# A change to a kernel

A Trainium2 kernel in Tile. Each change is traced through the code before it is run; then its result is given, and at the end why.

## The inputs

From the reference program:

~~~python
D_MODEL = 1024
BATCH = 1
SEQ = 512
DEPTH = 1
D_POOL = D_MODEL // 2
POOL_WINDOWS = (2, 4, 8, 16)
N_POOL_GROUPS = len(POOL_WINDOWS)
POOL_GROUP_DIM = D_POOL // N_POOL_GROUPS
V_HEAD_DIM = 64
N_HEADS = (D_MODEL // 2) // V_HEAD_DIM
D_ATTN = N_HEADS * V_HEAD_DIM
D_MIX = D_POOL + D_ATTN
QK_NOPE_DIM = 64
QK_ROPE_DIM = 32
QK_DIM = QK_NOPE_DIM + QK_ROPE_DIM
Q_LORA_RANK = D_MODEL // 4
KV_LORA_RANK = D_MODEL // 8
ROPE_THETA = 10000.0
Q_BLOCK = 128
D_IN_PROJ = D_POOL + Q_LORA_RANK + KV_LORA_RANK + QK_ROPE_DIM
N_EXPERTS = 32
TOP_K = 4
D_EXPERT = D_MODEL
SWIGLU_ALPHA = 1.702
SWIGLU_LIMIT = 7.0
MOE_BLOCK = 128
RMS_EPS = 1e-6
kernel_name = 'hymba_pool_mla_moe_block'
_drawn_inputs = setup_inputs
def setup_inputs(seed: int = 0) -> dict:
    key = jax.random.key(seed)
    ks = jax.random.split(key, 24)
    L, D, E, F = DEPTH, D_MODEL, N_EXPERTS, D_EXPERT
    nrm = lambda k, shape, fan_in: jax.random.normal(k, shape, jnp.float32) * (fan_in ** -0.5)
    gain = lambda k, shape: 1.0 + 0.05 * jax.random.normal(k, shape, jnp.float32)
    small = lambda k, shape: 0.01 * jax.random.normal(k, shape, jnp.float32)
    x = jax.random.normal(ks[0], (BATCH, SEQ, D), jnp.float32)
    positions = jnp.broadcast_to(jnp.arange(SEQ, dtype=jnp.int32), (BATCH, SEQ))
    return {
        'x': x,
        'positions': positions,
        'g_attn_norm': gain(ks[1], (L, D)),
        'w_in': nrm(ks[2], (L, D, D_IN_PROJ), D),
        'w_pool': nrm(ks[3], (L, N_POOL_GROUPS, POOL_GROUP_DIM, POOL_GROUP_DIM), POOL_GROUP_DIM),
        'b_pool': small(ks[4], (L, N_POOL_GROUPS, POOL_GROUP_DIM)),
        'pool_scale': gain(ks[5], (L, D_POOL)),
        'g_q_a': gain(ks[6], (L, Q_LORA_RANK)),
        'w_q_b': nrm(ks[7], (L, Q_LORA_RANK, N_HEADS * QK_DIM), Q_LORA_RANK),
        'g_kv_a': gain(ks[8], (L, KV_LORA_RANK)),
        'w_kv_b': nrm(ks[9], (L, KV_LORA_RANK, N_HEADS * (QK_NOPE_DIM + V_HEAD_DIM)), KV_LORA_RANK),
        'g_out_pool': gain(ks[10], (L, D_POOL)),
        'g_out_attn': gain(ks[11], (L, D_ATTN)),
        'w_out': nrm(ks[12], (L, D_MIX, D), D_MIX),
        'g_ffn_norm': gain(ks[13], (L, D)),
        'w_router': nrm(ks[14], (L, D, E), D),
        'b_router': small(ks[15], (L, E)),
        'w_gate_up': nrm(ks[16], (L, E, D, 2 * F), D),
        'b_gate_up': small(ks[17], (L, E, 2 * F)),
        'w_down': nrm(ks[18], (L, E, F, D), F),
        'b_down': small(ks[19], (L, E, D)),
        'g_final': gain(ks[20], (D,)),
    }
def setup_inputs(seed=0):
    import zlib
    import numpy as np
    out = dict(_drawn_inputs(seed))
    spreads = {}
    factors = {'b_gate_up': 8.0, 'b_down': 8.0}
    for name, (base, spread) in spreads.items():
        noise = np.random.default_rng([zlib.crc32(name.encode()), seed]).standard_normal(out[name].shape)
        drawn = base * np.exp(spread * noise) if base else spread * noise
        out[name] = __import__('jax').numpy.asarray(drawn.astype(out[name].dtype))
    for name, factor in factors.items():
        out[name] = (out[name] * factor).astype(out[name].dtype)
    return out
~~~

## The kernel

This version passes the check below. Parts that the changes do not touch are left out, as marked.

~~~python
# ... lines 1 to 4 stand in the diff
import concourse.tile as tile
from concourse import mybir
from concourse._compat import with_exitstack
from concourse.masks import make_identity
F32 = mybir.dt.float32
F32R = mybir.dt.float32r
BF16 = mybir.dt.bfloat16
F16 = mybir.dt.float16
# ... lines 13 to 17 left out
PSUM = bass.MemoryType.PSUM
DRAM = bass.MemoryType.DRAM
P = 128
T = 512
NT = 4
D = 1024
KD = 8
H = 8
E = 32
EPS = 1e-6
WINDOWS = (2, 4, 8, 16)
NRING = 2
NRINGB = 2
BOOST = float(1 << 20)
# ... lines 32 to 42 stand in the diff
XKV = ("SVSV", "SSSS")
NRAW = 4
NPR = 7
LAGN = 5
C_ATTN, C_FFN, C_QA, C_KVA, C_BPOOL, C_PSC, C_OPOOL, C_OATTN, C_INV, C_SGN, C_E, C_KEY = 0, 8, 16, 18, 19, 23, 27, 31, 35, 36, 37, 38
NVEC = 39
def rsqrt(nc, pool, out, ms, tag, eng=None):
# ... lines 50 to 57 left out
    for _ in range(3):
# ... lines 59 to 65 left out
def rsqrt_col(nc, pool, out, ms, tag):
# ... lines 67 to 72 left out
    for _ in range(3):
        v.scalar_tensor_tensor(t, out, m2, out, op0=ALU.mult, op1=ALU.mult)
        v.scalar_tensor_tensor(out, t, 1.5, out, op0=ALU.add, op1=ALU.mult)
def mm3(nc, out, shi, slo, mhi, mlo, first, last):
    nc.tensor.matmul(out, lhsT=shi, rhs=mhi, start=first, stop=False)
    nc.tensor.matmul(out, lhsT=shi, rhs=mlo, start=False, stop=False)
    nc.tensor.matmul(out, lhsT=slo, rhs=mhi, start=False, stop=last)
@with_exitstack
def block_kernel(ctx: ExitStack, tc: tile.TileContext, xT, x, pos, vecs, w_in, w_pool, w_qb, w_kvb, w_out,
                 w_router, b_router, w_gate_up, b_gate_up, w_down, b_down, g_final, ranks, out, dbg=None):
    nc = tc.nc
    V, S, G, PE = nc.vector, nc.scalar, nc.gpsimd, nc.tensor
    dma = nc.sync.dma_start
    cst = ctx.enter_context(tc.tile_pool(name="cst", bufs=1))
    ring = ctx.enter_context(tc.tile_pool(name="ring", bufs=NRING))
    qk = ctx.enter_context(tc.tile_pool(name="qk", bufs=4))
    hbp = ctx.enter_context(tc.tile_pool(name="hbp", bufs=2))
# ... lines 90 to 105 left out
    pools = {"ps": phase_p.enter_context(tc.tile_pool(name="ps", bufs=1, space=PSUM))}
    wv = phase_a.enter_context(tc.tile_pool(name="wv", bufs=1))
    wa = phase_a.enter_context(tc.tile_pool(name="wa", bufs=1))
    wk = phase_a.enter_context(tc.tile_pool(name="wk", bufs=1))
    def scr(name, dt=F32, n=T):
        return wk.tile([P, n], dt, tag="scr", bufs=NSCR, name=name)
    def pt(name, tag="ps", bufs=7):
        return pools["ps"].tile([P, T], F32, tag=tag, bufs=bufs, name=name)
    negmask = wk.tile([P, P], BF16, name="negmask")
    G.memset(negmask, 0.0)
    G.affine_select(out=negmask, in_=negmask, compare_op=ALU.is_ge, fill=-1e30, base=0,
                    pattern=[[-1, P]], channel_multiplier=1)
# ... lines 118 to 121 left out
    G.affine_select(out=triu, in_=triu, compare_op=ALU.is_gt, fill=0.0, base=0, pattern=[[1, P]],
                    channel_multiplier=-1)
    iota_s = cst.tile([P, P], F32, name="iota_s")
    G.iota(iota_s, pattern=[[1, P]], base=1, channel_multiplier=0, allow_small_or_imprecise_dtypes=True)
    iota_p1 = cst.tile([P, 1], F32, name="iota_p1")
    G.iota(iota_p1, pattern=[[0, 1]], base=1, channel_multiplier=1, allow_small_or_imprecise_dtypes=True)
# ... lines 128 to 130 left out
    G.iota(keyadd, pattern=[[-1, E]], base=E - 1, channel_multiplier=0, allow_small_or_imprecise_dtypes=True)
    G.memset(keyadd[:, 0:1], BOOST)
    wraw = {}
    def load_w(key, src):
        wraw[key] = wk.tile([P, T], F32, tag="wraw", bufs=NRAW, name="wraw")
        dma(wraw[key], src)
    def split_w(key, scale=None):
        raw = wraw.pop(key)
        hi = wk.tile([P, T], F32R, tag="whi", bufs=4, name="whi")
        lo = wk.tile([P, T], F32R, tag="wlo", bufs=4, name="wlo")
# ... lines 141 to 151 left out
    for k in range(KD):
        xt_raw.append(wk.tile([P, T], F32, tag="pr", bufs=NPR, name="xtraw"))
# ... lines 154 to 160 left out
    for hf in range(2):
# ... lines 162 to 174 left out
    V.tensor_tensor(wr, wr, gs.unsqueeze(2).to_broadcast([P, KD, E]), op=ALU.mult)
# ... lines 176 to 180 left out
    V.tensor_scalar(ang, ang, col(C_INV), None, op0=ALU.mult)
    MAGIC = 12582912.0
    V.tensor_scalar(rnd, ang, float(1.0 / (2 * np.pi)), MAGIC, op0=ALU.mult, op1=ALU.add)
    V.tensor_scalar(rnd, rnd, MAGIC, None, op0=ALU.subtract)
# ... lines 185 to 191 left out
    V.tensor_scalar(ang, ang, col(C_SGN), None, op0=ALU.mult)
# ... lines 193 to 199 left out
    hTs = {p: [qk.tile([P, 4, T], F32R, tag="slot", name=f"hT{p}") for _ in range(2)] for p in "hl"}
# ... lines 201 to 205 left out
    def col_sums(c0, sq, first=True, last=True):
# ... lines 207 to 219 left out
    def in_proj(grp, hooks):
        for k in range(KD):
# ... lines 222 to 224 left out
            hi, lo = split_w(("in", grp, k), col(C_ATTN + k))
# ... lines 226 to 235 left out
            junk = hbp.tile([P, D], F32, tag="hb", name="junk")
# ... lines 237 to 266 left out
        G.tensor_tensor(sqs[1], sqs[1], sqs[2], op=ALU.add)
# ... lines 268 to 288 left out
    PAD = 16
# ... lines 290 to 296 left out
    for g, w in enumerate(WINDOWS):
        cur, step, lo_ = us[g], 1, 1
        while step < w:
            nxt = scr("win", F32, PAD + T)
# ... lines 301 to 308 left out
    kTs, qTs = ([qk.tile([P, 4, T], F32, tag="slot", name=name) for _ in range(2)] for name in ("kT", "qT"))
    kT, qT = ([v[h // 4][:, h % 4] for h in range(H)] for v in (kTs, qTs))
    vt = wv.tile([P, NT, T], F32, name="vt")
    hi, lo = split_w(("kv", 0))
# ... lines 313 to 320 left out
    for hf in range(2):
        pq = [pt("pq") for _ in range(4)]
        for k in range(2):
            hi, lo = split_w(("q", hf, k))
# ... lines 325 to 329 left out
    hi, lo = split_w(("kv", 1))
# ... lines 331 to 337 left out
    def scores(h, qt):
        L = (qt + 1) * P
        s_ = pt("s")
# ... lines 341 to 353 left out
    def flip(h, qt):
        if qt == 0:
            prts[h] = hbp.tile([P, NT, T], F32, tag="hb", name="prT")
        L = (qt + 1) * P
        pr, _ = probs.pop((h, qt))
# ... lines 359 to 391 left out
    def mixer(g, dh, dl):
        pm = pt("pm")
# ... lines 394 to 417 left out
    def out_proj(z, c, tt):
        cs = slice(c * T, (c + 1) * T)
# ... lines 420 to 432 left out
    parts = {}
# ... lines 434 to 445 left out
    bias = cst.tile([96, 2 * D], BF16, name="bias")
    def bias_parts(c):
        cs = slice(c * T, (c + 1) * T)
# ... lines 449 to 455 left out
        G.tensor_tensor(braw, braw, bt, op=ALU.subtract)
# ... lines 457 to 474 left out
    for _ in fill:
# ... lines 476 to 484 left out
    hb = [hbp.tile([P, NT, D], F16, tag="hb", name=f"hb{i}") for i in range(2)]
# ... lines 486 to 498 left out
    def row_parts(t):
        for c in range(2):
            cs = slice(c * T, (c + 1) * T)
# ... lines 502 to 538 left out
        (V.tensor_copy if XKV[c][t] == "V" else S.copy)(xk, tp)
    def places(out_, m, tt=range(NT)):
# ... lines 541 to 565 left out
    def first_tiles():
        rows = wk.tile([2 * E, P], F32, name="lrows")
# ... lines 568 to 574 left out
        yield from first_rows(range(2))
    def run(g):
        for _ in g:
            pass
# ... lines 579 to 581 left out
    pools["ps"] = phase_p.enter_context(tc.tile_pool(name="ps2", bufs=1, space=PSUM, reuse_waits="tile"))
    for b in range(2):
        rows0[b] = pt("rows0", "rows", 2)
# ... lines 585 to 587 left out
    todo = [flip_rows(0, 0), flip_rows(0, 1), first_logits(0)]
    for t in range(2, NT):
        todo += [flip_rows(0, t), last_logits(0, t)]
    for t in range(NT):
        for _ in out_proj(1, 1, [t]):
            for _ in range(FILL1):
                while todo and next(todo[0], 0) == 0:
                    todo.pop(0)
# ... lines 596 to 598 left out
        todo.append(flip_rows(1, t))
        if t == 1:
            todo.append(first_logits(1))
        elif t > 1:
            todo.append(last_logits(1, t))
        if t == FT:
            todo.append(first_tiles())
    for g in todo:
# ... lines 607 to 612 left out
        run(first_rows([t]))
    phase_a.close()
    sp = ctx.enter_context(tc.tile_pool(name="sp", bufs=4, reuse_waits="tile"))
# ... lines 616 to 652 stand in the diff
        for t in range(NT):
            if big(r):
                V.tensor_scalar(oh[:, t, :], iota_s, src[:, t:t + 1], None, op0=ALU.is_equal)
            else:
                V.tensor_scalar(oh[:, t, :].rearrange("p (a b) -> p a b", a=2),
                                iota_s[:, 0:64].unsqueeze(1).to_broadcast([P, 2, 64]), src[:, t:t + 1], None,
                                op0=ALU.is_equal)
        onehot[r] = oh
# ... lines 661 to 667 stand in the diff
            V.tensor_scalar(idx, slots[r][:, 5:6], 0.0, None, op0=ALU.max)
        else:
# ... lines 670 to 676 stand in the diff
    def gather(r):
        if big(r):
            hi = mo.tile([P, KD, P], F32R, tag="xgh", bufs=1, name="xgh")
            lo = mo.tile([P, KD, P], F32R, tag="xgl", bufs=1, name="xgl")
            xg[r] = hi, lo
            def split_rows(d, v):
                g = gs[:, d:d + 1]
                S.activation(hi[:, d, :], v, AF.Copy, scale=g)
                V.scalar_tensor_tensor(lo[:, d, :], v, g, hi[:, d, :].bitcast(F32), op0=ALU.mult, op1=ALU.subtract)
        else:
            xs = mo.tile([P, KD, P], F32, tag="xgs", bufs=2, name="xgs")
            xg[r] = xs[:, :, 0:64]
            if mate(r) is not None:
                xg[mate(r)] = xs[:, :, 64:P]
        if r == 0:
            for d in range(KD):
                split_rows(d, rows0[d // 4][:, d % 4 * P:(d % 4 + 1) * P])
            return
        xr = rows.pop(r)
        for b in range(2):
            pb = bank("m")
            for i in range(4):
                d = 4 * b + i
                PE.transpose(pb[:, i * P:(i + 1) * P], xr[:, d * P:(d + 1) * P], ident)
            v = pb.rearrange("p (a b) -> p a b", b=P)
            if big(r):
                for i in range(4):
                    split_rows(4 * b + i, v[:, i, :])
            else:
                V.tensor_tensor(xs[:, 4 * b:4 * b + 4, :], v, gs[:, 4 * b:4 * b + 4].unsqueeze(2).to_broadcast([P, 4, P]),
                                op=ALU.mult)
            yield
    def slot_info(r, ax=None):
        ax = aux[:, :, r, :] if ax is None else ax
        oh = onehot.pop(r)
# ... lines 712 to 718 stand in the diff
        slots[r] = sl
    def split(src, eng):
        hi = sp.tile([P, D], F32R, tag="mhi", name="mhi")
        lo = sp.tile([P, D], F32R, tag="mlo", name="mlo")
# ... lines 723 to 768 stand in the diff
        u = mo.tile([P, T], F32, tag="au", bufs=2, name="au")
        if gbias is not None:
            V.tensor_tensor(g, gb, gbias, op=ALU.add)
            V.tensor_tensor(u, ub, ubias, op=ALU.add)
            gb, ub = g, u
        V.tensor_scalar(g, gb, 7.0, None, op0=ALU.min)
        S.activation(sg, g, AF.Sigmoid, scale=1.702)
        V.tensor_scalar(u, ub, 7.0, -7.0, op0=ALU.min, op1=ALU.max)
# ... lines 777 to 791 stand in the diff
                yield
            tp = bank("m")
            for j in range(4):
                PE.transpose(tp[:, j * P:(j + 1) * P], u[:, j * P:(j + 1) * P], ident)
            if big(r):
                v = tp.rearrange("p (a b) -> p a b", b=P)
                S.copy(hi[:, 4 * c:4 * c + 4, :], v)
                V.tensor_tensor(lo[:, 4 * c:4 * c + 4, :], v, hi[:, 4 * c:4 * c + 4, :].bitcast(F32),
# ... lines 800 to 839 stand in the diff
                scat["s"] = [mo.tile([P, T], F32R, tag=f"ss{c}", bufs=1, name=f"ss{c}") for c in range(2)]
            yh, yl = yb["s"]
            places = [(slice(64 * q, 64 * q + 64), q ^ par) for q in range(2)]
            for ps_, c in places:
                V.tensor_scalar(scat["s"][c][ps_, :], iota_t[ps_, :], slots[r][ps_, 5:6], None, op0=ALU.is_equal)
            for ps_, c in places:
                S.activation(yh[ps_, c], db[ps_, :], AF.Copy, scale=slots[r][ps_, 6:7])
            for ps_, c in places:
                V.scalar_tensor_tensor(yl[ps_, c], db[ps_, :], slots[r][ps_, 6:7], yh[ps_, c].bitcast(F32),
                                       op0=ALU.mult, op1=ALU.subtract)
    def down_last(r, gf):
        at = actT.pop(r)
        yh = mo.tile([P, 2, T], F32R, tag="ybh", bufs=1, name="ybh")
        yl = mo.tile([P, 2, T], F32R, tag="ybl", bufs=1, name="ybl")
        sc = mo.tile([P, T], F32R, tag="sc", bufs=1, name="sc")
        V.tensor_scalar(sc, iota_t, slots[r][:, 5:6], None, op0=ALU.is_equal)
# ... lines 856 to 870 stand in the diff
            for t in range(NT):
                for i, v in enumerate((yh, yl)):
                    PE.matmul(pb[t], lhsT=sc[:, t * P:(t + 1) * P], rhs=v[:, c], start=False, stop=(i == 1))
                V.tensor_tensor(y[:, t, cs], y[:, t, cs], pb[t], op=ALU.add)
# ... lines 875 to 880 stand in the diff
            pb = bank("m")
            todo = [(gT[:, ts], bd[:, cs])] if with_bias else []
            todo += [(sc[:, ts], v) for c_, sc, vs in parts if c_ == c for v in vs]
            for i, (a, b) in enumerate(todo):
                PE.matmul(pb, lhsT=a, rhs=b, start=(i == 0), stop=(i == len(todo) - 1))
            V.tensor_tensor(y[:, t, cs], y[:, t, cs], pb, op=ALU.add)
            if after is not None:
                after(t, c)
            yield
    def spread(gf):
        for c in range(2):
            cs = slice(c * T, (c + 1) * T)
            pb = bank("m")
            PE.matmul(pb, lhsT=ones[0:1, :], rhs=gf[0:1, cs], start=True, stop=True)
            S.copy(gf[:, cs], pb)
    def final_norm(gf):
# ... lines 897 to 899 left out
        o = [sp.tile([P, D], F32, tag="mhi", name="o") for _ in range(NT)]
        def half(t, c):
            cs = slice(c * T, (c + 1) * T)
            yt = y[:, t, cs]
            junk = sp.tile([P, T], F32, tag="mlo", name="junk")
            S.activation(junk, yt, AF.Square, accum_out=sf[:, t, c:c + 1])
            ts = slice(t, t + 1)
            if c == 0:
                G.tensor_tensor(o[t][:, cs], yt, gf[:, cs], op=ALU.mult)
                V.tensor_scalar(mf[:, ts], sf[:, t, 0:1], 1.0 / D, EPS, op0=ALU.mult, op1=ALU.add)
                return
            V.scalar_tensor_tensor(mf[:, ts], sf[:, t, 1:2], 1.0 / D, mf[:, ts], op0=ALU.mult, op1=ALU.add)
            a, b = FN[t]
            if b == t + 1:
# ... lines 914 to 917 left out
                for q in range(a, b):
                    V.scalar_tensor_tensor(o[q][:, cs], y[:, q, cs], rf[:, q:q + 1], gf[:, cs], op0=ALU.mult,
                                           op1=ALU.mult)
                    S.activation(o[q][:, 0:T], o[q][:, 0:T], AF.Copy, scale=rf[:, q:q + 1])
# ... lines 922 to 925 left out
    G.iota(iota_t, pattern=[[1, T]], base=0, channel_multiplier=0, allow_small_or_imprecise_dtypes=True)
    onehot[0] = oh0
    for _ in gather(0):
        pass
    phase_p.close()
    pools["pm"] = ctx.enter_context(tc.tile_pool(name="pm", bufs=1, space=PSUM, reuse_waits="tile"))
# ... lines 932 to 961 left out
    V.tensor_reduce(den, ex, axis=AX.X, op=ALU.add)
    V.reciprocal(den, den)
    V.tensor_tensor(ex, ex, den.unsqueeze(2).to_broadcast([P, NT, 4]), op=ALU.mult)
    V.tensor_tensor(eq, eq, ex.rearrange("p t j -> p (t j)").unsqueeze(2).to_broadcast([P, NT * 4, E]), op=ALU.mult)
    V.tensor_reduce(pg[:, :, 1, :], eq.rearrange("p (t j) e -> p t e j", j=4), axis=AX.X, op=ALU.add)
    if dbg and "pg" in dbg:
        dma(dbg["pg"].rearrange("(t p) a e -> p t a e", p=P), pg)
    bd = mo.tile([96, D], F32R, tag="ysh", bufs=1, name="bd")
    bdraw = [mo.tile([96, T], F32, tag=tag, bufs=n, name="bdraw") for tag, n in (("xgs", 2), ("ats", 1))]
    def bias_down():
        for c in range(2):
            cs = slice(c * T, (c + 1) * T)
            S.copy(bd[:, cs], bdraw[c])
            G.tensor_tensor(bd[32:64, cs], bdraw[c][32:64, :], bd[32:64, cs].bitcast(F32), op=ALU.subtract)
    m4b = mo.tile([P, E], BF16, name="m4b")
    eid = mo.tile([1, E], I32, name="eid")
# ... lines 978 to 983 left out
    def ordering():
# ... lines 985 to 990 left out
        V.tensor_scalar(gt, keyr, keyc, None, op0=ALU.is_gt)
        V.tensor_reduce(rank, gt, axis=AX.X, op=ALU.add)
        m4 = rp.tile([P, E], F32, name="m4")
        V.tensor_scalar(m4, posrank, rank, None, op0=ALU.is_equal)
        mblk = rp.tile([2 * E, 2 * E], F32, name="mblk")
        G.memset(mblk, 0.0)
        V.tensor_copy(mblk[0:E, 0:E], m4[0:E, :])
        V.tensor_copy(mblk[E:2 * E, E:2 * E], m4[E:2 * E, :])
        V.tensor_copy(m4b, m4)
# ... lines 1000 to 1002 left out
        V.tensor_tensor(g3[:, :, 2, :], pg[:, :, 1, :], g3[:, :, 0, :].bitcast(F32), op=ALU.subtract)
        yield
# ... lines 1005 to 1017 stand in the diff
        pgv = pgo[:, 0:NT * 2 * E].rearrange("p (t a e) -> p t a e", t=NT, a=2)
        V.tensor_copy(posm, pgv[:, :, 0, :])
        ga = rp.tile([P, NT, E], F32, name="ga")
        V.tensor_scalar(ga, pgv[:, :, 1, :], SCALE, None, op0=ALU.mult)
        yield
        for c in range(2):
            S.dma_start(bdraw[c], b_down[:, c * T:(c + 1) * T].unsqueeze(0).to_broadcast([3, E, T]))
        for t in range(NT):
            G.memset(aux[:, t, :, 0], float(t * P))
        V.tensor_copy(aux[:, :, :, 1], iota_p1.unsqueeze(2).to_broadcast([P, NT, E]))
        V.tensor_copy(aux[:, :, :, 2], ga)
        V.tensor_tensor(aux[:, :, :, 3], ga, aux[:, :, :, 2], op=ALU.subtract)
        yield
        gp = bank("m")
        for t in range(NT):
            PE.transpose(gp[0:96, t * P:(t + 1) * P], g3[:, t].rearrange("p a e -> p (a e)").bitcast(F32), ident)
        S.copy(gT, gp[0:96, :])
        yield
        bias_down()
        capc = rp.tile([P, 1], F32, name="capc")
        V.tensor_scalar(capc, rank, float(NBIG), 64.0, op0=ALU.is_lt, op1=ALU.mult)
        V.tensor_scalar(capc, capc, 64.0, None, op0=ALU.add)
        over = rp.tile([P, 1], F32, name="over")
        V.tensor_tensor(over, cn[:, E:E + 1], capc, op=ALU.subtract)
        nblk = rp.tile([P, 1], F32, name="nblk")
        nb4 = rp.tile([P, 4], F32, name="nb4")
        V.tensor_scalar(nb4, iota_t[:, 0:T].rearrange("p (a b) -> p a b", b=P)[:, :, 0], over, None, op0=ALU.is_lt)
        V.tensor_reduce(nblk, nb4, axis=AX.X, op=ALU.add)
# ... lines 1046 to 1052 stand in the diff
        V.tensor_copy(st[:, 0:1], stp[0:E, 0:1])
        V.tensor_tensor(st[:, 1:2], st[:, 0:1], nblk[0:E], op=ALU.add)
        V.scalar_tensor_tensor(st[:, 2:3], st[:, 0:1], -float(P), capc[0:E], op0=ALU.mult, op1=ALU.add)
        V.tensor_copy(nov, stp[0:1, 1:2])
# ... lines 1057 to 1061 left out
        G.memset(movb, 0.0)
# ... lines 1063 to 1065 left out
        V.tensor_copy(sbc, st[:, 2:3].to_broadcast([E, P]))
        yield
        ovp = bank("m")
# ... lines 1069 to 1075 stand in the diff
        V.scalar_tensor_tensor(obase, iota_t[:, 0:E], float(P), ovs[:, 0:E], op0=ALU.mult, op1=ALU.add)
        ove_s = rp.tile([1, E], I32, name="ove_s")
        V.tensor_copy(ove_s, ovs[0:1, E:2 * E])
        ovl = mo.tile([P, E, NT, 2], F32, tag="ats", bufs=1, name="ovl")
        ovv = ovp[:, 0:NT * 2 * E].rearrange("p (t a e) -> p e t a", t=NT, a=2)
        V.tensor_tensor(ovl[:, :, :, 0], ovv[:, :, :, 0], obase.unsqueeze(2).to_broadcast([P, E, NT]),
                        op=ALU.subtract)
# ... lines 1083 to 1093 stand in the diff
        yield from g
    groups = {}
    for r in range(1, E):
        if big(r):
            groups[r] = [r]
        elif KINDS[:r].count("S") % 2 == 0:
            groups[r] = [r] + [q for q in (mate(r),) if q is not None]
    def arrive(r):
        for q in groups[r]:
            select(q)
# ... lines 1104 to 1184 stand in the diff
        e1 = mo.tile([1, 1], I32, name="e1")
        dma(e1, ove[0:1, bass.ds(i, 1)])
# ... lines 1187 to 1193 stand in the diff
        ax = mo.tile([P, NT, 4], F16, name="ax")
        V.tensor_copy(ax[:, :, 0:2], aux[:, :, 0, 0:2])
        gr = mo.tile([P, NT], F32, name="gr")
        V.tensor_scalar(gr, ovc[:, :, 1], SCALE, None, op0=ALU.mult)
        V.tensor_copy(ax[:, :, 2], gr)
        V.tensor_tensor(ax[:, :, 3], gr, ax[:, :, 2], op=ALU.subtract)
        select("o", ovc)
        slot_info("o", ax)
# ... lines 1202 to 1212 stand in the diff
        for _ in combine(["o"], after=final_norm(gf)):
            pass
def position_ranks():
    b, n, r = 0, NBIG, []
    for k in KINDS:
        r.append(b if k == "B" else n)
        b, n = (b + 1, n) if k == "B" else (b, n + 1)
    return np.array(r, np.float32)
def layout(i):
# ... lines 1222 to 1240 left out
    return dict(xT=f(x.T), x=f(x), pos=f(i["positions"]), vecs=f(vecs), w_in=f(w_in),
# ... lines 1242 to 1244 left out
                b_down=f(i["b_down"][0]), g_final=f(i["g_final"][None, :]),
                ranks=f(position_ranks()[None, :]))
def kernel(**inputs):
    import concourse.bacc as bacc
    from concourse.bass_utils import run_bass_kernel_spmd
    nc = bacc.Bacc("TRN2", target_bir_lowering=False, num_devices=1)
    arrays, args = {}, {}
    for name, a in layout({k: np.asarray(v) for k, v in inputs.items()}).items():
# ... lines 1253 to 1259 left out
~~~

## The check

Each version is built for the chip and then run in the instruction-level simulator with its race detector on. The run must end, and the outputs must be finite and agree with the reference within bounds. A version can fail by a data race, a semaphore race, a deadlock, NaN or inf, wrong values, a read of memory that it has not written, or a refusal by the build. The simulator fills memory that was never written with NaN and refuses most reads of bytes that still belong to an earlier tile. Tile gives a tile its slot at its first write; tiles of one tag take their slots in the order in which the code first writes them, while other ready work may be reordered; a deadlock over slots is found when the kernel is built.

## Change 1, to the kernel above

~~~diff
--- before.py
+++ after.py
@@ -1,4 +1,3 @@
-import itertools
 from contextlib import ExitStack
 import numpy as np
 import concourse.bass as bass
@@ -32,11 +31,11 @@
 SCALE = 1024.0
 KINDS = "BSSS" + "BS" * 12 + "SSSS"
 NBIG = KINDS.count("B")
-assert len(KINDS) == 32 and KINDS[0] == "B" and "BB" not in KINDS and KINDS.endswith("SS") and NBIG % 2 == 1
+assert len(KINDS) == 32 and KINDS[0] == "B" and KINDS.endswith("SS") and NBIG % 2 == 1
 NSCR = 8
 PNORM = 4
 FILLG = 3
-NPRE = 3
+GAPX, GAPY, GAPEND = 5, 2, 3
 FILL1 = 2
 FT = 3
 FN = ((0, 1), (1, 3), (1, 3), (3, 4))
@@ -616,37 +615,47 @@
     mo = ctx.enter_context(tc.tile_pool(name="mo", bufs=1, reuse_waits="tile"))
     ringb = ctx.enter_context(tc.tile_pool(name="ringb", bufs=NRINGB, reuse_waits="tile"))
     def bank(tag):
-        return pools["pm"].tile([P, T], F32, tag=tag, bufs={"gu": 6, "m": 2}[tag], name=tag)
+        return pools["pm"].tile([P, T], F32, tag=tag, bufs={"x": 4, "y": 2, "m": 2}[tag], name=tag)
     nslot = [0]
+    nring = NRING + 4 + NRINGB + 1
+    pair = []
     def slot():
-        i = nslot[0] % (NRING + 4 + NRINGB)
+        i = nslot[0] % nring
         nslot[0] += 1
+        if i == nring - 1:
+            if not pair:
+                pair.append(hbp.tile([P, 2, D], F32, tag="hb", name="xr"))
+            return hbp.tile([P, 2 * D], F32, tag="hb", name="slot")
         return (ring if i < NRING else qk if i < NRING + 4 else ringb).tile([P, 2 * D], F32, tag="slot", name="slot")
     wslots = {}
-    def load_gate_up(r, w):
-        for k in range(KD):
+    def load_gate_up(r, w, ks=range(KD)):
+        for k in ks:
             wslots[r, "gu", k] = slot()
             dma(wslots[r, "gu", k], w[k * P:(k + 1) * P, :])
-    def load_down(r, w, halves=False):
-        n = 4 if halves else 2
-        for c in range(2 if halves else 1):
-            for k in range(KD // n):
-                v = slot().rearrange("p (a d) -> p a d", a=n)
-                cs = slice(c * T, (c + 1) * T) if halves else slice(0, D)
-                dma(v, w[n * k * P:n * (k + 1) * P, cs].rearrange("(a p) d -> p a d", p=P))
-                for a in range(n):
-                    wslots[r, "dn", n * k + a, c] = v[:, a, :]
+    def load_down(r, w, js=range(KD // 2)):
+        for j in js:
+            v = slot()
+            dma(v.rearrange("p (a d) -> p a d", a=2), w[2 * j * P:2 * (j + 1) * P, :].rearrange("(a p) d -> p a d", p=P))
+            wslots[r, "dn", j] = v
+    def load_down_last(r, w, j):
+        c, k = j // 2, j % 2
+        v = slot().rearrange("p (a d) -> p a d", a=4)
+        dma(v, w[4 * k * P:4 * (k + 1) * P, c * T:(c + 1) * T].rearrange("(a p) d -> p a d", p=P))
+        for a in range(4):
+            wslots[r, "last", 4 * k + a, c] = v[:, a, :]
     wdown = {}
     def load_expert(r, e):
         gu, wdown[r] = (w[e] if isinstance(e, int) else w[bass.ds(e, 1)].rearrange("a k d -> (a k) d")
                         for w in (w_gate_up, w_down))
-        load_gate_up(r, gu)
-    load_expert(0, 0)
+        return gu
+    load_gate_up(0, load_expert(0, 0))
     load_down(0, wdown[0])
     iota_t = mo.tile([P, T], F32, name="iota_t")
     onehot, slots, xg, yb, scat, actT = {}, {}, {}, {}, {}, {}
     def big(r):
         return r == "o" or KINDS[r] == "B"
+    def onx(r):
+        return big(r) or r == E - 1
     def select(r, ovc=None):
         oh = mo.tile([P, NT, P], F16, tag="oh", bufs=2, name="oh")
         src = ovc[:, :, 0] if r == "o" else posm[:, :, r]
@@ -661,7 +670,7 @@
     def mate(r):
         q = next((q for q in range(r + 1, E) if not big(q)), None)
         return q
-    rows, idxs = {}, {}
+    rows, nfetch = {}, [0]
     def fetch(r):
         idx = mo.tile([P, 1], I32, tag="idx", bufs=2, name="idx")
         if big(r):
@@ -670,7 +679,8 @@
             q = mate(r)
             V.tensor_scalar(idx[0:64], slots[r][0:64, 5:6], 0.0, None, op0=ALU.max)
             V.tensor_scalar(idx[64:P], slots[r if q is None else q][64:P, 5:6], 0.0, None, op0=ALU.max)
-        rows[r] = hbp.tile([P, D], F32, tag="hb", name="xr")
+        rows[r] = pair[0][:, nfetch[0] % 2, :]
+        nfetch[0] += 1
         G.indirect_dma_start(out=rows[r], out_offset=None, in_=hrow,
                              in_offset=bass.IndirectOffsetOnAxis(ap=idx[:, 0:1], axis=0), bounds_check=T - 1,
                              oob_is_err=False)
@@ -712,7 +722,7 @@
         sp = bank("m")
         for t in range(NT):
             PE.matmul(sp[:, 0:4], lhsT=oh[:, t, :], rhs=ax[:, t, :], start=(t == 0), stop=(t == NT - 1))
-        sl = mo.tile([P, 7], F32, tag="sl", bufs=6, name="sl")
+        sl = mo.tile([P, 7], F32, tag="sl", bufs=8, name="sl")
         V.tensor_copy(sl[:, 0:4], sp[:, 0:4])
         V.tensor_scalar(sl[:, 5:6], sl[:, 0:1], sl[:, 1:2], -1.0, op0=ALU.add, op1=ALU.add)
         V.tensor_scalar(sl[:, 6:7], sl[:, 2:3], sl[:, 3:4], 1.0 / SCALE, op0=ALU.add, op1=ALU.mult)
@@ -723,46 +733,49 @@
         S.copy(hi, src)
         eng.tensor_tensor(lo, src, hi.bitcast(F32), op=ALU.subtract)
         return hi, lo
-    presplit = {}
-    def split_ahead(r):
-        for k in range(NPRE):
-            for hf in range(2):
-                presplit[r, k, hf] = split(wslots[r, "gu", k][:, hf * D:(hf + 1) * D], G if hf else V)
-    def gate_up(r, *beside):
-        banks = [bank("gu") for _ in range(4 if big(r) else 2)]
-        def biases():
+    presplit, banks = {}, {}
+    nsplit = [0]
+    def split_item(r, what, k):
+        w = wslots.pop((r, what, k))
+        out_ = []
+        for hf in range(2):
+            out_.append(split(w[:, hf * D:(hf + 1) * D], G if nsplit[0] % 4 == 1 else V))
+            nsplit[0] += 1
+        presplit[r, what, k] = out_
+    def biases(r, first=True):
+        for c in range(4):
+            bs = bias[:, c * T:(c + 1) * T]
+            if big(r):
+                PE.matmul(banks[r][c], lhsT=m4b[0:96, r:r + 1].to_broadcast([96, P]), rhs=bs, start=first,
+                          stop=not first)
+            else:
+                q = 64 * (c % 2)
+                PE.matmul(banks[r][c // 2][q:q + 64, :], lhsT=m4b[0:96, r:r + 1].to_broadcast([96, 64]), rhs=bs,
+                          start=True, stop=False)
+    def gate_up(r, k):
+        first = r == 0 or r == "o"
+        if k == 0:
+            banks[r] = [bank("x" if onx(r) else "y") for _ in range(4 if big(r) else 2)]
+            if not first:
+                biases(r)
+        if big(r):
+            todo = [(hf, c) for hf in range(2) for c in range(2)] if k < KD - 1 else [
+                (hf, c) for c in range(2) for hf in range(2)]
+            parts = presplit.pop((r, "gu", k))
+            for n, (hf, c) in enumerate(todo):
+                cs = slice(c * T, (c + 1) * T)
+                mm3(nc, banks[r][2 * hf + c], xg[r][0][:, k, :], xg[r][1][:, k, :], parts[hf][0][:, cs],
+                    parts[hf][1][:, cs], first and k == 0, r != 0 and k == KD - 1)
+                if n == 1:
+                    yield
+        else:
+            w = wslots.pop((r, "gu", k))
             for c in range(4):
-                bs = bias[:, c * T:(c + 1) * T]
-                if big(r):
-                    PE.matmul(banks[c], lhsT=m4b[0:96, r:r + 1].to_broadcast([96, P]), rhs=bs, start=r > 0, stop=r == 0)
-                else:
-                    q = 64 * (c % 2)
-                    PE.matmul(banks[c // 2][q:q + 64, :], lhsT=m4b[0:96, r:r + 1].to_broadcast([96, 64]), rhs=bs,
-                              start=True, stop=False)
-        first = r == 0 or r == "o"
-        if not first:
-            biases()
-        for k in range(KD):
-            w = wslots.pop((r, "gu", k))
-            if big(r):
-                todo = [(hf, c) for hf in range(2) for c in range(2)] if k < KD - 1 else [
-                    (hf, c) for c in range(2) for hf in range(2)]
-                parts = [presplit.pop((r, k, hf), None) or
-                         split(w[:, hf * D:(hf + 1) * D], G if (2 * k + hf) % 4 == 1 else V) for hf in range(2)]
-                for hf, c in todo:
-                    cs = slice(c * T, (c + 1) * T)
-                    mm3(nc, banks[2 * hf + c], xg[r][0][:, k, :], xg[r][1][:, k, :], parts[hf][0][:, cs],
-                        parts[hf][1][:, cs], first and k == 0, r != 0 and k == KD - 1)
-            else:
-                for c in range(4):
-                    q = 64 * (c % 2)
-                    PE.matmul(banks[c // 2][q:q + 64, :], lhsT=xg[r][:, k, :], rhs=w[:, c * T:(c + 1) * T],
-                              start=False, stop=(k == KD - 1))
-            for v in beside:
-                next(v, None)
-        if r == 0:
-            biases()
-        return banks
+                q = 64 * (c % 2)
+                PE.matmul(banks[r][c // 2][q:q + 64, :], lhsT=xg[r][:, k, :], rhs=w[:, c * T:(c + 1) * T],
+                          start=False, stop=(k == KD - 1))
+        if r == 0 and k == KD - 1:
+            biases(0, False)
     def swiglu(gb, ub, gbias=None, ubias=None):
         g = mo.tile([P, T], F32, tag="ag", bufs=1, name="ag")
         sg = mo.tile([P, T], F32, tag="as", bufs=1, name="as")
@@ -777,15 +790,16 @@
         V.scalar_tensor_tensor(u, u, 1.0, g, op0=ALU.add, op1=ALU.mult)
         V.tensor_tensor(u, u, sg, op=ALU.mult)
         return u
-    def act(r, banks):
-        return [swiglu(banks[c], banks[2 + c]) for c in range(2)] if big(r) else [swiglu(*banks)]
+    def act(r):
+        b = banks.pop(r)
+        return [swiglu(b[c], b[2 + c]) for c in range(2)] if big(r) else [swiglu(*b)]
     def turn(r, us_):
         if big(r):
             hi = mo.tile([P, KD, P], F32R, tag="ath", bufs=1, name="ath")
             lo = mo.tile([P, KD, P], F32R, tag="atl", bufs=1, name="atl")
             actT[r] = hi, lo
         else:
-            at = mo.tile([P, 2, 4, 64], F32, tag="ats", bufs=1, name="ats")
+            at = mo.tile([P, 2, 4, 64], F32, tag="ath" if onx(r) else "ats", bufs=1, name="ats")
             actT[r] = at.rearrange("p a b s -> p (a b) s")
         for c, u in enumerate(us_):
             if c:
@@ -800,40 +814,46 @@
                                 op=ALU.subtract)
             else:
                 S.copy(at, tp.rearrange("p (b a s) -> p a b s", b=4, a=2))
-    def down(r, *beside):
+    def down(r, j):
+        if j == 0:
+            banks[r] = [bank("x") for _ in range(2)] if big(r) else [bank("y")]
+        last = j == KD // 2 - 1
         if big(r):
-            hi, lo = actT.pop(r)
-            banks = [bank("gu") for _ in range(2)]
-            for k in range(KD):
-                for v in beside:
-                    next(v, None)
-                wh, wl = split(wslots[r, "dn", k, 0], G if k % 2 == 0 else V)
-                for n, (a, b) in enumerate(((hi, wh), (hi, wl), (lo, wh))):
+            hi, lo = actT[r]
+            parts = presplit.pop((r, "dn", j))
+            for a, (wh, wl) in enumerate(parts):
+                k = 2 * j + a
+                for n, (s_, m_) in enumerate(((hi, wh), (hi, wl), (lo, wh))):
                     for c in range(2):
-                        PE.matmul(banks[c], lhsT=a[:, k, :], rhs=b[:, c * T:(c + 1) * T], start=(k == 0 and n == 0),
-                                  stop=(k == KD - 1 and n == 2))
+                        PE.matmul(banks[r][c], lhsT=s_[:, k, :], rhs=m_[:, c * T:(c + 1) * T],
+                                  start=(k == 0 and n == 0), stop=(k == KD - 1 and n == 2))
+                if a == 0:
+                    yield
+            if not last:
+                return
+            del actT[r]
             yh = mo.tile([P, 2, T], F32R, tag="ybh", bufs=1, name="ybh")
             yl = mo.tile([P, 2, T], F32R, tag="ybl", bufs=1, name="ybl")
             ga_ = slots[r][:, 6:7]
-            for c in range(2):
-                S.activation(yh[:, c], banks[c], AF.Copy, scale=ga_)
-                V.scalar_tensor_tensor(yl[:, c], banks[c], ga_, yh[:, c].bitcast(F32), op0=ALU.mult, op1=ALU.subtract)
+            for c, b in enumerate(banks.pop(r)):
+                S.activation(yh[:, c], b, AF.Copy, scale=ga_)
+                V.scalar_tensor_tensor(yl[:, c], b, ga_, yh[:, c].bitcast(F32), op0=ALU.mult, op1=ALU.subtract)
             sc = mo.tile([P, T], F32R, tag="sc", bufs=1, name="sc")
             V.tensor_scalar(sc, iota_t, slots[r][:, 5:6], None, op0=ALU.is_equal)
             yb[r] = yh, yl
             scat[r] = sc, sc
         else:
-            at = actT.pop(r)
-            db = bank("gu")
+            at, db = actT[r], banks[r][0]
             par = KINDS[:r].count("S") % 2
-            for k in range(KD):
-                for v in beside:
-                    next(v, None)
-                w = wslots[r, "dn", k, 0]
+            w = wslots.pop((r, "dn", j)).rearrange("p (a d) -> p a d", a=2)
+            for k in range(2 * j, 2 * j + 2):
                 for q in range(2):
                     c = q ^ par
-                    PE.matmul(db[64 * q:64 * q + 64, :], lhsT=at[:, k, :], rhs=w[:, c * T:(c + 1) * T],
+                    PE.matmul(db[64 * q:64 * q + 64, :], lhsT=at[:, k, :], rhs=w[:, k - 2 * j, c * T:(c + 1) * T],
                               start=(k == 0), stop=(k == KD - 1))
+            if not last:
+                return
+            del actT[r], banks[r]
             if par == 0:
                 yb["s"] = (mo.tile([P, 2, T], F32R, tag="ysh", bufs=1, name="ysh"),
                            mo.tile([P, 2, T], F32R, tag="ysl", bufs=1, name="ysl"))
@@ -856,15 +876,15 @@
         after = final_norm(gf)
         for c in range(2):
             cs = slice(c * T, (c + 1) * T)
-            pb = [bank("gu") for _ in range(NT)]
+            db = bank("y")
+            for k in range(KD):
+                q = 64 * (k % 2)
+                PE.matmul(db[q:q + 64, :], lhsT=at[:, k, :], rhs=wslots[r, "last", k, c], start=(k < 2),
+                          stop=(k >= KD - 2))
+            pb = [bank("x") for _ in range(NT)]
             for t in range(NT):
                 for i, v in enumerate(yb["s"]):
                     PE.matmul(pb[t], lhsT=scat["s"][c][:, t * P:(t + 1) * P], rhs=v[:, c], start=(i == 0), stop=False)
-            db = bank("gu")
-            for k in range(KD):
-                q = 64 * (k % 2)
-                PE.matmul(db[q:q + 64, :], lhsT=at[:, k, :], rhs=wslots[r, "dn", k, c], start=(k < 2),
-                          stop=(k >= KD - 2))
             S.activation(yh[:, c], db, AF.Copy, scale=slots[r][:, 6:7])
             V.scalar_tensor_tensor(yl[:, c], db, slots[r][:, 6:7], yh[:, c].bitcast(F32), op0=ALU.mult,
                                    op1=ALU.subtract)
@@ -875,6 +895,8 @@
                 after(t, c)
     def combine(keys, with_bias=False, after=None):
         parts = [(c, sc, [v[:, c] for v in yb[key]]) for key in keys for c, sc in enumerate(scat.pop(key))]
+        return combine_parts(parts, with_bias, after)
+    def combine_parts(parts, with_bias, after):
         for t, c in sorted([(t, c) for t in range(NT) for c in range(2)], key=lambda v: v[after is not None]):
             ts = slice(t * P, (t + 1) * P)
             cs = slice(c * T, (c + 1) * T)
@@ -1005,13 +1027,13 @@
         eidp = bank("m")
         PE.matmul(eidp[0:1, 0:E], lhsT=cols[0:E, C_E:C_E + 1], rhs=m4[0:E, :], start=True, stop=True)
         V.tensor_copy(eid, eidp[0:1, 0:E])
-        pgp = bank("gu")
+        pgp = bank("y")
         for t in range(NT):
             PE.transpose(pgp[0:2 * E, t * P:(t + 1) * P], pg[:, t].rearrange("p a e -> p (a e)"), ident)
         pgT = mo.tile([2 * E, T], F32, tag="sc", bufs=1, name="pgT")
         V.tensor_copy(pgT, pgp[0:2 * E, :])
         yield
-        pgo = bank("gu")
+        pgo = bank("y")
         for t in range(NT):
             PE.matmul(pgo[:, t * 2 * E:(t + 1) * 2 * E], lhsT=pgT[:, t * P:(t + 1) * P], rhs=mblk, start=True,
                       stop=True)
@@ -1046,7 +1068,7 @@
         nblkb = rp.tile([P, 1], BF16, name="nblkb")
         V.tensor_copy(nblkb, nblk)
         yield
-        stp = bank("gu")
+        stp = bank("y")
         PE.matmul(stp[0:E, 0:1], lhsT=triu[0:E, 0:E], rhs=nblkb[0:E], start=True, stop=True)
         PE.matmul(stp[0:1, 1:2], lhsT=onesb[0:E, 0:1], rhs=nblkb[0:E], start=True, stop=True)
         st = rp.tile([E, 3], F32, name="ovst")
@@ -1069,7 +1091,7 @@
         for t in range(NT):
             PE.matmul(ovp[:, t * 2 * E:(t + 1) * 2 * E], lhsT=pgT[:, t * P:(t + 1) * P], rhs=movb, start=True,
                       stop=True)
-        ovs = bank("gu")
+        ovs = bank("y")
         PE.matmul(ovs[:, 0:E], lhsT=sbc, rhs=mov, start=True, stop=True)
         PE.matmul(ovs[0:1, E:2 * E], lhsT=cols[0:E, C_E:C_E + 1], rhs=mov, start=True, stop=True)
         obase = rp.tile([P, E], F32, name="obase")
@@ -1083,11 +1105,47 @@
         V.tensor_copy(ovl[:, :, :, 1], ovv[:, :, :, 1])
         dma(ovt, ovl.rearrange("p e t a -> p e (t a)"))
         dma(ove, ove_s)
-    steps = [("gu", 0), ("dn", 0), ("gu", 1), ("gu", 2), ("dn", 1), ("gu", 3), ("dn", 2), ("gu", 4), ("dn", 3),
-             ("gu", 5), ("dn", 4), ("dn", 5)]
-    for r in range(6, E, 2):
-        steps += [("gu", r), ("gu", r + 1), ("dn", r), ("dn", r + 1)]
-    assert sorted(steps) == sorted((w, r) for w in ("gu", "dn") for r in range(E))
+    def items(r):
+        return [("gu", r, k) for k in range(KD)] + [("dn", r, j) for j in range(KD // 2)]
+    tx = [v for r in range(E) if big(r) or r == E - 1 for v in items(r)]
+    ty = [v for r in range(E) if not big(r) and r < E - 1 for v in items(r)]
+    blocks, nx, ny = [tx[:KD]], KD, 0
+    ends = len(tx) - KD // 2
+    gx = gy = 0
+    while nx < len(tx) or ny < len(ty):
+        if nx == ends:
+            want = len(ty)
+        elif nx == KD or tx[nx][0] == "dn" and tx[nx][2] == 0 and gx < GAPX:
+            want = max(ny + GAPX - gx, round((len(ty) - GAPEND) * (nx - KD) / (ends - KD)))
+        else:
+            want = round((len(ty) - GAPEND) * (nx - KD) / (ends - KD))
+        n = 0
+        while ny < min(want, len(ty)) and not (ty[ny][0] == "dn" and ty[ny][2] == 0 and gy < GAPY):
+            n, gx = n + 1, gx + 1
+            if ty[ny] == ("gu", ty[ny][1], KD - 1):
+                gy = 0
+            ny += 1
+        if n:
+            blocks.append(ty[ny - n:ny])
+        n = min(2, len(tx) - nx)
+        for v in tx[nx:nx + n]:
+            gy += 1
+            if v[0] == "gu" and v[2] == KD - 1:
+                gx = 0
+        nx += n
+        if n:
+            blocks.append(tx[nx - n:nx])
+    plan = [v for b in blocks for v in b]
+    assert sorted(plan) == sorted(tx + ty)
+    loads, late = [], []
+    for b in blocks:
+        if big(b[0][1]):
+            loads += b + late
+            late = []
+        else:
+            late += b
+    loads += late
+    xorder = [v for v in plan if big(v[1])]
     def later(g, n):
         for _ in range(n):
             yield
@@ -1104,81 +1162,99 @@
             yield
             slot_info(q)
         fetch(r)
-    def load(i):
-        if i >= len(steps):
-            return
-        what, r = steps[i]
+    wgu = {}
+    def load(what, r, k):
         if r == 0:
             return
+        if r not in wgu:
+            wgu[r] = load_expert(r, nc.sync.value_load(eid[0:1, r:r + 1], min_val=0, max_val=E - 1))
         if what == "gu":
-            ev = nc.sync.value_load(eid[0:1, r:r + 1], min_val=0, max_val=E - 1)
-            load_expert(r, ev)
-        else:
-            load_down(r, wdown[r], r == E - 1)
-    waiting, loaded = [], 0
-    rest, turned, arriving, gathering = ordering(), iter(()), iter(()), iter(())
+            load_gate_up(r, wgu[r], [k])
+        elif r == E - 1:
+            load_down_last(r, wdown[r], k)
+        else:
+            load_down(r, wdown[r], [k])
+    def firsts(g):
+        return plan.index(("gu", g, 0))
+    fetch_at, turn_at = {}, {}
+    bigs = [r for r in range(E) if big(r)]
+    for g in groups:
+        if g == 1:
+            continue
+        turn_at[g] = firsts(g) - 7
+        if big(g):
+            turn_at[g] = max(turn_at[g], plan.index(("gu", bigs[bigs.index(g) - 1], KD - 1)) + 2)
+        fetch_at[g] = max(KD, turn_at[g] - 12)
+    queues = {"turn": [], "gather": [], "arrive": [], "rest": []}
+    def step(drain=()):
+        for name, q in queues.items():
+            while q:
+                if next(q[0], 0) == 0:
+                    q.pop(0)
+                    continue
+                if name not in drain:
+                    break
+    loaded, nsp = 0, 0
+    rest = ordering()
     next(rest)
-    fetched, gathered = set(), set()
-    for i, (what, r) in enumerate(steps):
-        if i:
-            while loaded < i + 3:
-                load(loaded)
-                loaded += 1
-        ahead = {g: steps.index(("gu", g)) - i for g in groups}
-        for g, n in ahead.items():
-            if n <= (2 if big(g) else 1) and g not in gathered and i > 0:
-                gathered.add(g)
-                gathering = itertools.chain(gathering, later(gather(g), 5 if g == 1 else 1))
-            if n <= 4 and g not in fetched and i > 0:
-                fetched.add(g)
-                arriving = itertools.chain(arriving, arrive(g))
-        if what == "gu":
-            if r == E - 1:
-                gf = mo.tile([P, D], F32, tag="xgh", bufs=1, name="gf")
-                dma(gf[0:1, :], g_final)
-            banks = gate_up(r, rest, turned, arriving, gathering)
-            for v in (rest, turned, arriving, gathering):
-                for _ in v:
-                    pass
-            rest = iter(())
+    def opening():
+        for _ in range(3):
+            next(rest)
+            yield
+        yield from arrive(1)
+        yield
+        slot_info(0)
+        yield
+        yield from rest
+        yield from gather(1)
+    for i, (what, r, k) in enumerate(plan):
+        if i == 1:
+            queues["rest"].append(opening())
+        while i and loaded < min(i + 14, len(loads)):
+            load(*loads[loaded])
+            loaded += 1
+        if big(r):
+            n = xorder.index((what, r, k))
+            while nsp <= min(n, len(xorder) - 1):
+                split_item(xorder[nsp][1], xorder[nsp][0], xorder[nsp][2])
+                nsp += 1
+        for g, at in fetch_at.items():
+            if at == i:
+                queues["arrive"].append(arrive(g))
+        for g, at in turn_at.items():
+            if at == i:
+                queues["gather"].append(gather(g))
+        if (what, r, k) == ("gu", E - 1, 0):
+            gf = mo.tile([P, D], F32, tag="xgh", bufs=1, name="gf")
+            dma(gf[0:1, :], g_final)
+        if k == 0 and what == "gu" and r > 0:
+            assert r in xg, (r, i)
+        if what == "dn" and k == 0:
+            step(("turn",))
+        if what == "dn" and k == KD // 2 - 1:
+            step(("rest",))
+        if (what, r, k) == ("dn", E - 1, 0):
+            step(queues)
+            down_last(r, gf)
+            break
+        for _ in gate_up(r, k) if what == "gu" else down(r, k):
+            step()
+        if big(r) and nsp < len(xorder) and nsp <= n + 2:
+            while nsp < len(xorder) and nsp <= n + 2:
+                split_item(xorder[nsp][1], xorder[nsp][0], xorder[nsp][2])
+                nsp += 1
+        if what == "gu" and k == KD - 1:
             if r == 0:
-                slot_info(0)
-                fetched.add(1)
-                for _ in arrive(1):
-                    pass
+                step(("rest",))
             if r == E - 1:
                 spread(gf)
-            us_ = act(r, banks)
-            turned = turn(r, us_)
-            if steps[i + 1] == ("dn", r):
-                for _ in turned:
-                    pass
-            else:
-                turned = later(turned, 3)
-        elif r == E - 1:
-            for v in (turned, arriving, gathering):
-                for _ in v:
-                    pass
-            down_last(r, gf)
-        else:
-            if steps[i + 1][0] == "gu" and big(steps[i + 1][1]):
-                split_ahead(steps[i + 1][1])
-            down(r, rest, turned, arriving, gathering)
-            for v in (rest, turned, arriving, gathering):
-                for _ in v:
-                    pass
-            rest = iter(())
-            nsmall = KINDS[:r + 1].count("S")
+            queues["turn"].append(later(turn(r, act(r)), 2))
+        if what == "dn" and k == KD // 2 - 1:
             if big(r):
-                waiting.append(r)
-            elif nsmall % 2 == 0:
-                if r < E - 2:
-                    waiting.append("s")
-        if waiting:
-            w, q = steps[i + 1]
-            if not big(q) and (w == "gu" or "s" in waiting and KINDS[:q].count("S") % 2 == 0):
-                rest, waiting = combine(waiting, 0 in waiting), []
-    assert not waiting
+                queues["rest"].append(combine([r], r == 0))
+            elif KINDS[:r + 1].count("S") % 2 == 0 and r != ty[-1][1]:
+                queues["rest"].append(combine(["s"]))
+        step()
     rt.close()
     nv = nc.values_load(nov[0:1, 0:1], min_val=0, max_val=E)
     with tc.For_i(0, nv, 1) as i:
@@ -1187,7 +1263,7 @@
         ev = nc.sync.value_load(e1, min_val=0, max_val=E - 1)
         ovc = mo.tile([P, NT, 2], F32, name="ovc")
         dma(ovc, ovt[:, bass.ds(i, 1), :].rearrange("p a (t b) -> p (a t) b", b=2))
-        load_expert("o", ev)
+        load_gate_up("o", load_expert("o", ev))
         load_down("o", wdown["o"])
         bl = slot()
         dma(bl, b_gate_up[bass.ds(ev, 1), :].rearrange("a d -> (a d)").partition_broadcast(P))
@@ -1202,11 +1278,18 @@
         fetch("o")
         for _ in gather("o"):
             pass
-        b4 = gate_up("o")
+        for k in range(KD):
+            split_item("o", "gu", k)
+            for _ in gate_up("o", k):
+                pass
+        b4 = banks.pop("o")
         us_ = [swiglu(b4[c], b4[2 + c], bl[:, c * T:(c + 1) * T], bl[:, D + c * T:D + (c + 1) * T]) for c in range(2)]
         for _ in turn("o", us_):
             pass
-        down("o")
+        for j in range(KD // 2):
+            split_item("o", "dn", j)
+            for _ in down("o", j):
+                pass
         gf = mo.tile([P, D], F32, tag="xgh", bufs=1, name="gf")
         dma(gf[0:1, :], g_final)
         spread(gf)
~~~

### Trace

1. Hunks in order.
 - Constants: `itertools` and `NPRE` go, and GAPX, GAPY, GAPEND = 5, 2, 3 arrive. The KINDS assertion loosens.
 - `bank`: tags gu 6 / m 2 become x 4 / y 2 / m 2.
 - `slot`: a ninth position is taken from `hbp` tag "hb", plus a permanent `pair` tile.
 - Loads: loaders work per item, and `load_down_last` is added.
 - `fetch`: writes alternate halves of `pair[0]`.
 - `sl`: bufs goes from 6 to 8.
 - `split_item`, `biases`, `gate_up`, `act`, `turn`, `down` become per-item, with a shared `banks` dict. Expert 31 uses tag "ath".
 - `down_last`: db is on y and computed first, pb is on x.
 - `combine` is split in two. The ordering banks move from gu to y.
 - The fixed `steps` list becomes a computed plan from `tx`, `ty`, `blocks`. The main loop follows it; the overflow loop only takes over the per-item calls.

2. Banks. 4 + 2 + 2 = 8 tiles of [P, 512] F32, 2 KiB each, which is all eight PSUM banks; the passing code had 6 + 2. A big gate_up takes four x and its down takes two x. A small one takes two y, then one y. `down_last` takes one y and four x per half. Closed by `bufs={"x": 4, "y": 2, "m": 2}[tag]`.

3. The hb tag. `hb0` is [P, 4, 1024] F16 = 8 KiB; the new slot [P, 2048] F32 and pair [P, 2, 1024] F32 are also 8 KiB, so no growth. `load_gate_up(0)` takes ring positions 0..7 and `load_down(0)` takes 8, 0, 1, 2. So position 8 first holds down item 0 of expert 0, and `pair` is created there but first written by `fetch(1)`.
   Can the two buffers lock? Slot calls 12..16 carry gate_up 1 items 0..4 and call 17, item 5, is the next hb tile. If call 17 is written before fetch(1), the pair waits for the split of ("dn", 0, 0), which depends on expert 0's matmuls and not on the fetch. If it comes after, call 17 waits for the same split. No cycle is visible either way.

4. Opening. At i = 0 the queues are empty, and `opening()` joins at i = 1. Expert 1's first gate_up is plan index 8. By `step(("rest",))` at i = 7 the opening is exhausted, including `gather(1)`, so `assert r in xg` holds. `biases(0, False)` at k = 7 reads `m4b`, whose write is in `ordering`, of which several parts have been advanced by then. Slots of `sl` are small and eight deep.

5. Big-expert splits. At the item with xorder index n, items up to n are split before use, then up to n + 2 after it. Each item takes two mhi and two mlo tiles out of 4 bufs. The matmuls that free them depend only on earlier splits. Closed by `while nsp <= min(n, len(xorder) - 1)`.

6. Plan sizes. KINDS has 13 B (0, 4, 6, ..., 26) and 19 S. `tx` is 13 bigs plus expert 31: 14 × 12 = 168. `ty` is 18 × 12 = 216. `ends` = 164. nx starts at 8 and moves by 2, so it reaches 164 exactly. First trip: nx = 8, want = max(0 + 5 - 0, 0) = 5, and gate_up 1 items 0..4 are emitted.
   The last small in `ty` is expert 30 at indices 204..215: gate_up 204..211, down 212..215. Expert 29 has 192..203, down 200..203.

7. Late trips, with round(213 (nx - 8) / 156).
   - nx = 150: 194.
   - nx = 152 is ("dn", 26, 0) with gx = 0: want = max(194 + 5, 197) = 199.
   - nx = 154: 199.
   - nx = 156: want 202; index 199 is gate_up 7 of expert 29 and sets gy = 0, and index 200 is a dn 0, so ny stops at 200. The two tx items raise gy to 2.
   - nx = 158: want 205, ny = 205.
   - nx = 160: 208.
   - nx = 162: 210.27, so ny = 210.
   The boost clause cannot raise ny above 210 here, as the last boost, at nx = 152, gave 199.

8. Trip nx = 164. `if nx == ends: want = len(ty)` gives 216. Index 210 is ("gu", 30, 6). Index 211 is ("gu", 30, 7), and `if ty[ny] == ("gu", ty[ny][1], KD - 1): gy = 0` resets gy. Index 212 is ("dn", 30, 0) and gy = 0 < GAPY = 2, so the while stops with ny = 212. The block appended next is tx[164:166] = ("dn", 31, 0), ("dn", 31, 1).
   Does another trip still place expert 30's down before it? No: nx = 166 gives want 216 with gy = 2, so indices 212..215 are emitted after ("dn", 31, 0). `assert sorted(plan) == sorted(tx + ty)` still passes, since it ignores order.

9. Consequence in the main loop. At `if (what, r, k) == ("dn", E - 1, 0):` the code runs `step(queues)`, `down_last(r, gf)` and `break`. The four ("dn", 30, j) items sit behind it and never run. `step(queues)` drains only the queued generators (turns, combines), and `down` is never queued. Expert 31's weights are loaded by then, as i + 14 = 390 exceeds 384, so `wslots[r, "last", k, c]` exists and no KeyError hides the fault.

10. What `down_last` then reads. Expert 29 has 16 smalls before it, so par = 0: it makes new `yb["s"]` and `scat["s"]` tiles. Its writes are `places = [(slice(64 * q, 64 * q + 64), q ^ par) ...]`: partitions 0..63 for c = 0 and 64..127 for c = 1. Expert 30, with par = 1, was to write the complementary halves.
   `PE.matmul(pb[t], lhsT=scat["s"][c][:, t * P:(t + 1) * P], rhs=v[:, c], ...)` reads all 128 partitions. For c = 0, partitions 64..127 of ss0, and of ysh and ysl, were never written in these tiles. These tags have one buffer, so the bytes hold the pair (27, 28)'s data. Nothing zeroes them. The check refuses such a read.

11. Does something else fail at the same place first? Expert 31's turn and expert 30's turn are both drained beforehand, so `actT.pop(31)` succeeds. Expert 30's down slots are loaded and unread, which blocks nothing. `db = bank("y")` needs one of the two y banks; expert 30's gate banks are read by `act(30)` and released. Within `down_last` the db matmuls read written data. The pb matmuls come next.

12. Remaining: the overflow loop calls `split_item` before every `gate_up` and `down` item, so `presplit.pop` finds its key; the pair tile there is the same one. `combine(["s"])` excludes `ty[-1][1]` = 30, as `down_last` needs that pair. These close.

13. Weighing. The slot sharing in hb remains a slight deadlock risk, but no cycle was found. The scheduling fault in steps 8 to 10 is arithmetic and certain on every instruction schedule: expert 30's down projection is dropped, and the last combination reads halves of ss0, ysh and ysl that no instruction wrote for those tiles. If the stale bytes were let through, the values would be wrong, but the refusal of the read comes first. The forecast is a read of memory that still holds another tile's data.

Verdict before the run: it reads memory that it has not written, or goes out of bounds (chance of passing: 4 in 100).

### Result

The version read memory that it had not written, or went out of bounds.

~~~text
RuntimeError: Attempt to read data for sbuf tensor eid_2251 (id: 395) accessed memory that's potentially conflicting with
  - junk2_1772 (line 490, id: 327)
~~~

## Trying a fix

The message says that `eid` is read while its bytes still belong to `junk2`: no write of `eid` precedes the read. `next(rest)` runs `ordering` only to its first yield, and `V.tensor_copy(eid, eidp[0:1, 0:E])` lies behind it. At i = 1 `opening()` is only queued; then `while i and loaded < min(i + 14, len(loads))` takes loads 0..14. Entries 10..14 are gate_up 1 items 0..4, so `load` calls `value_load(eid...)` before any `step`. Two steps follow within i = 1, the first of which writes `eid`. Starting loads at i = 2 suffices: everything needed until then is preloaded, and `ordering` stays paced between matmuls. Separately, steps 8 and 9 hold: `GAPY` drops expert 30's down; lifting that gap from `ends` on restores it.

~~~diff
--- before.py
+++ after.py
@@ -1121,5 +1121,5 @@
             want = round((len(ty) - GAPEND) * (nx - KD) / (ends - KD))
         n = 0
-        while ny < min(want, len(ty)) and not (ty[ny][0] == "dn" and ty[ny][2] == 0 and gy < GAPY):
+        while ny < min(want, len(ty)) and not (nx < ends and ty[ny][0] == "dn" and ty[ny][2] == 0 and gy < GAPY):
             n, gx = n + 1, gx + 1
             if ty[ny] == ("gu", ty[ny][1], KD - 1):
@@ -1211,5 +1211,5 @@
         if i == 1:
             queues["rest"].append(opening())
-        while i and loaded < min(i + 14, len(loads)):
+        while i > 1 and loaded < min(i + 14, len(loads)):
             load(*loads[loaded])
             loaded += 1
~~~

At i = 2 the write of `eid` stands before its first `value_load`, and loads 0..15 are then issued, the same total as before. At nx = 164 indices 210..215 all precede ("dn", 31, 0); the drain of "turn" before ("dn", 30, 0) supplies its activations. No tile is added. The remaining risk is an unseen fault over the `hb` slots or the swapped load order; recounting the first loads finds no cycle. Chance of passing: 72 in 100.

The patched version passed the check.

The pass confirms that the `eid` fault is gone; the patched version was not run on a chip. "before any `step`" is false: trip 0 steps twice, on empty queues. "the first of which writes `eid`" guesses that the left-out lines hold no further `yield`; the pass needs the write within two resumptions. The patch cures the fault, giving up prefetch in trip 1 and expert 30's `GAPY` gap; no run tested the second hunk alone.

## Why change 1 failed

The deciding rule comes from the check: the simulator refuses most reads of bytes that still belong to an earlier tile.

The previous kernel advanced `rest` throughout `gate_up(0)` and drained it before its loads at i = 1, so the index was written before any load asked for it.

On a chip the read would have no producer to wait for, and stale bytes would choose expert 1's weights: harm, not run.

The trace in hindsight. The class was right by a wrong cause. Step 13 decided on expert 30's dropped down; the message names `eid`, met at i = 1. Step 4 looked at `opening` but never tested the loads in that same trip.

Step 1 is inexact: of the functions it calls per-item, `biases`, `act` and `turn` still take a whole expert.

Step 2 is inexact: expert 31 is a small one, but `bank("x" if onx(r) else "y")` gives it two x banks.

Step 3 is false in one phrase, "call 17, item 5". Call 17 is `("gu", 4, 0)`, because the want at nx = 12 is 5 and expert 1's items 5 to 7 enter only at nx = 14.

Step 5 says too much in "depend only on earlier splits": those matmuls also read `xg[r]` or `actT[r]`.

The recount of steps 6 to 10 holds: 164, 194, 199, 200, 205, 208, 210, 212. The second fault therefore stands in the printed code of the change but was not reached. In the patched version `nx < ends` removes it. The `slot` and `pair` lines are unchanged there, and no deadlock over `hb` was found when it was built.

To carry over. When a tile is written inside a generator and read outside it, find the trip that first issues the read, and check that the resumption which writes the tile comes before it. A `value_load` in a prefetch is such a read.
